# A change to a kernel

A Trainium2 kernel in Tile. Each change is traced through the code before it is run; then its result is given, and at the end why.

## The inputs

From the reference program:

~~~python
D_MODEL = 2048
BATCH = 1
SEQ = 512
DEPTH = 1
D_MIX = D_MODEL
NSA_WIDTH = D_MIX // 2
NSA_HEAD_DIM = 64
NSA_HEADS = NSA_WIDTH // NSA_HEAD_DIM
NSA_KV_HEADS = 4
NSA_GROUP = NSA_HEADS // NSA_KV_HEADS
NSA_KV_WIDTH = NSA_KV_HEADS * NSA_HEAD_DIM
CMP_BLOCK = 32
CMP_STRIDE = 16
CMP_HIDDEN = 4 * NSA_HEAD_DIM
SEL_BLOCK = 64
SEL_TOP = 8
SEL_BONUS = 1.0e4
WINDOW = 512
Q_BLOCK = 128
HGRN_WIDTH = D_MIX - NSA_WIDTH
HGRN_HEAD_DIM = 128
HGRN_HEADS = HGRN_WIDTH // HGRN_HEAD_DIM
HGRN_CHUNK = 64
EPS = 1e-6
NEG_INF = -1e30
IN_SPLITS = [NSA_WIDTH] + [NSA_KV_WIDTH] * 6 + [3 * NSA_HEADS, NSA_WIDTH] + [HGRN_WIDTH] * 4
D_IN = sum(IN_SPLITS)
kernel_name = "hymba_nsa_hgrn2_layer"
_drawn_inputs = setup_inputs
def setup_inputs(seed: int = 0) -> dict:
    key = jax.random.key(seed)
    ks = jax.random.split(key, 16)
    nrm = lambda k, shape, s: jax.random.normal(k, shape, dtype=jnp.float32) * s
    gain = lambda k, shape: 1.0 + nrm(k, shape, 0.02)
    return {
        "x": nrm(ks[0], (BATCH, SEQ, D_MODEL), 1.0),
        "norm_in": gain(ks[1], (DEPTH, D_MODEL)),
        "w_in": nrm(ks[2], (DEPTH, D_MODEL, D_IN), D_MODEL ** -0.5),
        "cmp_pe_k": nrm(ks[3], (DEPTH, CMP_BLOCK, NSA_HEAD_DIM), 0.1),
        "cmp_w1_k": nrm(ks[4], (DEPTH, CMP_BLOCK * NSA_HEAD_DIM, CMP_HIDDEN), (CMP_BLOCK * NSA_HEAD_DIM) ** -0.5),
        "cmp_w2_k": nrm(ks[5], (DEPTH, CMP_HIDDEN, NSA_HEAD_DIM), CMP_HIDDEN ** -0.5),
        "cmp_pe_v": nrm(ks[6], (DEPTH, CMP_BLOCK, NSA_HEAD_DIM), 0.1),
        "cmp_w1_v": nrm(ks[7], (DEPTH, CMP_BLOCK * NSA_HEAD_DIM, CMP_HIDDEN), (CMP_BLOCK * NSA_HEAD_DIM) ** -0.5),
        "cmp_w2_v": nrm(ks[8], (DEPTH, CMP_HIDDEN, NSA_HEAD_DIM), CMP_HIDDEN ** -0.5),
        "lower_bounds": nrm(ks[9], (DEPTH + 1, HGRN_WIDTH), 0.1),
        "nsa_out_norm": gain(ks[10], (DEPTH, NSA_WIDTH)),
        "hgrn_out_norm": gain(ks[11], (DEPTH, HGRN_WIDTH)),
        "w_out": nrm(ks[12], (DEPTH, D_MIX, D_MODEL), D_MIX ** -0.5),
        "final_norm": gain(ks[13], (D_MODEL,)),
    }
def setup_inputs(seed=0):
    import zlib
    import numpy as np
    out = dict(_drawn_inputs(seed))
    spreads = {}
    factors = {'norm_in': 2.769,
     'cmp_pe_k': 8.0,
     'nsa_out_norm': 32.608,
     'hgrn_out_norm': 31.459,
     'final_norm': 7.692,
     'cmp_pe_v': 4.57}
    for name, (base, spread) in spreads.items():
        noise = np.random.default_rng([zlib.crc32(name.encode()), seed]).standard_normal(out[name].shape)
        drawn = base * np.exp(spread * noise) if base else spread * noise
        out[name] = __import__('jax').numpy.asarray(drawn.astype(out[name].dtype))
    for name, factor in factors.items():
        out[name] = (out[name] * factor).astype(out[name].dtype)
    return out
~~~

## The kernel

This version passes the check below.

~~~python
from contextlib import ExitStack
import numpy as np
import concourse.bass as bass
import concourse.tile as tile
from concourse import mybir
from concourse._compat import with_exitstack
from concourse.masks import make_identity
FP32 = mybir.dt.float32
F32R = mybir.dt.float32r
I32 = mybir.dt.int32
AF = mybir.ActivationFunctionType
ALU = mybir.AluOpType
AX = mybir.AxisListType
P = 128
S = 512
D = 2048
NT = S // P
NK = D // P
HEADS = 16
GROUPS = 4
DH = 64
HH = 8
EPS = 1e-6
BIG = 1e30
WCOLS = 1024
WBUF = 10
NSLAB = 38
PJ = 4
AHEAD = 2
FILL = (62, 62.5, 62, 41)
KWB = 4
EVA = "AD"
C_Q, C_KC, C_VC, C_KS, C_VS, C_KW, C_VW, C_GT, C_ZA = 0, 1024, 1280, 1536, 1792, 2048, 2304, 2560, 2608
C_QH, C_FH, C_IH, C_ZH = 3632, 4656, 5680, 6704
@with_exitstack
def hymba_layer(ctx: ExitStack, tc: tile.TileContext, x, norm_in, w_in, pe_k, w1_k, w2_k,
                pe_v, w1_v, w2_v, lower_bounds, nsa_norm, hgrn_norm, w_out, final_norm, out):
    nc = tc.nc
    x2 = x.rearrange("b t d -> (b t) d")
    out2 = out.rearrange("b t d -> (b t) d")
    w_in2 = w_in.rearrange("l d c -> (l d) c")
    w_out2 = w_out.rearrange("l d c -> (l d) c")
    const = ctx.enter_context(tc.tile_pool(name="const", bufs=1))
    big = ctx.enter_context(tc.tile_pool(name="big", bufs=1))
    slab = ctx.enter_context(tc.tile_pool(name="slab", bufs=NSLAB))
    small = ctx.enter_context(tc.tile_pool(name="small", bufs=2))
    psum = ctx.enter_context(tc.tile_pool(name="psum", bufs=1, space=bass.MemoryType.PSUM))
    cnt = [0, 0]
    def nm(s):
        cnt[0] += 1
        return f"{s}_{cnt[0]}"
    def sl(dt=FP32):
        return slab.tile([P, 512], dt, name=nm("s"), tag="s")
    def b8(tag, dt=FP32):
        return big.tile([P, 2048], dt, name=nm(tag), tag=tag, bufs=1)
    def b4(tag, bufs, dt=FP32):
        return big.tile([P, WCOLS], dt, name=nm(tag), tag=tag, bufs=bufs)
    def pj():
        return psum.tile([P, 512], FP32, name=nm("pj"), tag="pj", bufs=PJ)
    def ps_lp():
        return psum.tile([P, 512], FP32, name=nm("lp"), tag="lp", bufs=2)
    def ps_tp():
        return psum.tile([P, 512], FP32, name=nm("tp"), tag="tp", bufs=1)
    def ps_ot():
        return psum.tile([P, 512], FP32, name=nm("ot"), tag="ot", bufs=1)
    def sm(n, tag, dt=FP32, bufs=2):
        return small.tile([P, n], dt, name=nm(tag), tag=tag, bufs=bufs)
    def run(*gens):
        st = [[g, t, 0.0] for g, t in gens]
        while st:
            e = min(st, key=lambda e: e[2] / e[1])
            try:
                c = next(e[0])
                e[2] = max([o[2] / o[1] for o in st if o is not e]) * e[1] + 1e-6 if c is None else e[2] + c
            except StopIteration:
                st.remove(e)
    def chain(*gens):
        for g in gens:
            yield from g
    def upto(gen, cost):
        while cost > 0:
            c = next(gen, None)
            if c is None:
                return
            cost -= c
            yield c
    ident = const.tile([P, P], FP32, name="ident")
    make_identity(nc, ident)
    def rsqrt(ss, n, inv, tag, bufs=2):
        a = sm(n, tag + "a", bufs=bufs)
        nc.vector.tensor_scalar(a, ss, inv, EPS, ALU.mult, ALU.add)
        yi = sm(n, tag + "i", I32, bufs=bufs)
        nc.vector.tensor_scalar(yi, a.bitcast(I32), 1, None, ALU.logical_shift_right)
        nc.vector.tensor_scalar(yi, yi, -1, 0x5F3759DF, ALU.mult, ALU.add)
        y = yi.bitcast(FP32)
        t = sm(n, tag + "t", bufs=bufs)
        for _ in range(3):
            nc.vector.tensor_tensor(t, y, y, ALU.mult)
            nc.vector.tensor_tensor(t, t, a, ALU.mult)
            nc.vector.tensor_scalar(t, t, -0.5, 1.5, ALU.mult, ALU.add)
            nc.vector.tensor_tensor(y, y, t, ALU.mult)
        return y
    warm = const.tile([1, 1], FP32, name="warm")
    nc.vector.memset(warm, 0.0)
    nc.scalar.activation(warm, warm, AF.Exp)
    rows_g = const.tile([16, P], FP32, name="rows_g")
    nc.sync.dma_start(out=rows_g, in_=norm_in.rearrange("l (k d) -> (l k) d", d=P))
    def load_raw(src, k0, kt, c0, c, eng=None):
        raw = b4("w", WBUF)[:, 0:kt * c].rearrange("p (k c) -> p k c", k=kt)
        (eng or nc.sync).dma_start(out=raw, in_=src[k0 * P:(k0 + kt) * P, c0:c0 + c].rearrange("(k p) c -> p k c", p=P))
        return raw
    FIRST = ((0, 2), (2, 2), (4, 4), (8, 4), (12, 4))
    xt, first_w = [], []
    for k0, kt in FIRST:
        cs = slice(k0 * P, (k0 + kt) * P)
        first_w.append(load_raw(w_in2, k0, kt, C_KC, 256))
        if kt == 2:
            w = b4("w", WBUF).rearrange("p (t c) -> p t c", t=NT)
            nc.sync.dma_start(out=w, in_=x2[:, cs].rearrange("(t p) c -> p t c", p=P))
            xt.append([w[:, t, :] for t in range(NT)])
        else:
            xt.append([sl() for _ in range(NT)])
            for t in range(NT):
                nc.sync.dma_start(out=xt[-1][t], in_=x2[t * P:(t + 1) * P, cs])
    rows = const.tile([64, P], FP32, name="rows")
    for r0, src in ((0, lower_bounds.rearrange("l (h d) -> (l h) d", d=P)),
                    (16, pe_k.rearrange("l (u i) d -> (l u) (i d)", i=2)),
                    (32, pe_v.rearrange("l (u i) d -> (l u) (i d)", i=2)),
                    (48, nsa_norm.rearrange("l (h d) -> (l h) d", d=P)),
                    (56, hgrn_norm.rearrange("l (h d) -> (l h) d", d=P))):
        nc.sync.dma_start(out=rows[r0:r0 + src.shape[0], :], in_=src)
    colp = ps_tp()
    nc.tensor.transpose(colp[:, 0:16], rows_g, ident[0:16, 0:16])
    col = const.tile([P, 80], FP32, name="col")
    nc.vector.tensor_copy(col[:, 0:16], colp[:, 0:16])
    hT = [[], []]
    for q in range(4):
        for part, tag in enumerate(("hh", "hl")):
            v = b8(f"{tag}{q}", F32R).rearrange("p (k t) -> p k t", k=4)
            hT[part] += [v[:, k, :] for k in range(4)]
    def split(src_ps, g, hi, lo):
        nc.scalar.mul(hi, src_ps, g)
        nc.vector.scalar_tensor_tensor(lo, src_ps, g, hi.bitcast(FP32), ALU.mult, ALU.subtract)
    def x_turn(c):
        k0, kt = FIRST[c]
        for k in range(kt):
            kk = k0 + k
            tps = (ps_lp, ps_tp, pj, ps_lp, ps_ot, pj)[kk % 6]()
            for t in range(NT):
                nc.tensor.transpose(tps[:, t * P:(t + 1) * P], xt[c][t][:, k * P:(k + 1) * P], ident)
            split(tps, col[:, kk:kk + 1], hT[0][kk], hT[1][kk])
    ss_in = const.tile([P, NT, 5], FP32, name="ss_in")
    def x_squares(c):
        n = FIRST[c][1] * P
        for t in range(NT):
            junk = sl()
            nc.scalar.activation(junk[:, 0:n], xt[c][t], AF.Square, accum_out=ss_in[:, t, c:c + 1])
    rs = const.tile([P, 2, NT], FP32, name="rs")
    rs_bc = const.tile([P, 512], FP32, name="rs_bc")
    def x_norm():
        ss = sm(NT, "ss")
        nc.vector.tensor_reduce(ss, ss_in, AX.X, ALU.add)
        nc.vector.tensor_copy(rs[:, 0, :], rsqrt(ss, NT, 1.0 / D, "rx"))
        nc.vector.tensor_scalar(rs[:, 1, :], rs[:, 0, :], 0.5, None, ALU.mult)
        bp = ps_tp()
        for t in range(NT):
            nc.tensor.transpose(bp[:, t * P:(t + 1) * P], rs[:, 0, t:t + 1].broadcast_to([P, P]), ident)
        nc.scalar.copy(rs_bc, bp)
    lbt = const.tile([P, 4, 8], FP32, name="lbt")
    lbB, lbA = lbt[:, 1], lbt[:, 3]
    def consts():
        colp = ps_tp()
        nc.tensor.transpose(colp[:, 0:64], rows, ident[0:64, 0:64])
        nc.vector.tensor_copy(col[:, 16:80], colp[:, 0:64])
        l0, l1 = col[:, 16:24], col[:, 24:32]
        mx = lbt[:, 0]
        nc.vector.tensor_tensor(mx, l0, l1, ALU.max)
        nc.vector.tensor_tensor(lbt[:, 1], l0, mx, ALU.subtract)
        nc.vector.tensor_tensor(lbt[:, 2], l1, mx, ALU.subtract)
        nc.scalar.activation(lbt[:, 1:3], lbt[:, 1:3], AF.Exp)
        nc.vector.tensor_tensor(lbt[:, 2], lbt[:, 2], lbt[:, 1], ALU.add)
        nc.vector.reciprocal(lbt[:, 2], lbt[:, 2])
        nc.vector.tensor_tensor(lbt[:, 0], lbt[:, 1], lbt[:, 2], ALU.mult)
        nc.vector.tensor_scalar(lbB, lbt[:, 0], -0.5, 0.5, ALU.mult, ALU.add)
        nc.vector.tensor_scalar(lbA, lbt[:, 0], 0.5, 0.5, ALU.mult, ALU.add)
    dist = const.tile([P, 512], FP32, name="dist")
    nc.gpsimd.iota(dist, pattern=[[-1, 512]], base=384, channel_multiplier=1,
                   allow_small_or_imprecise_dtypes=True)
    mbias = const.tile([P, 512], FP32, name="mbias")
    nc.gpsimd.memset(mbias, 0.0)
    nc.gpsimd.affine_select(out=mbias, in_=mbias, pattern=[[-1, 512]], compare_op=ALU.is_ge,
                            fill=BIG, base=384, channel_multiplier=1)
    distc = const.tile([P, NT, 32], FP32, name="distc")
    nc.gpsimd.iota(distc, pattern=[[P, NT], [-16, 32]], base=-31, channel_multiplier=1,
                   allow_small_or_imprecise_dtypes=True)
    maskc = const.tile([P, NT, 32], FP32, name="maskc")
    nc.gpsimd.memset(maskc, 0.0)
    nc.gpsimd.affine_select(out=maskc, in_=maskc, pattern=[[P, NT], [-16, 32]], compare_op=ALU.is_ge,
                            fill=BIG, base=-31, channel_multiplier=1)
    keepc = const.tile([P, NT, 32], FP32, name="keepc")
    nc.gpsimd.memset(keepc, 1.0)
    nc.gpsimd.affine_select(out=keepc, in_=keepc, pattern=[[P, NT], [-16, 32]], compare_op=ALU.is_ge,
                            fill=0.0, base=-31, channel_multiplier=1)
    hmf = [sl(), sl()]
    hmask = const.tile([P, 8, 128], I32, name="hmask")
    for m in hmf:
        nc.gpsimd.memset(m, 1.0)
    def window(v, h, step, lo, width):
        nc.gpsimd.affine_select(out=v, in_=v, pattern=[[0, 2], [-step, P // step], [0, h]], compare_op=ALU.is_ge,
                                fill=0.0, base=-lo, channel_multiplier=1)
        nc.gpsimd.affine_select(out=v, in_=v, pattern=[[0, 2], [step, P // step], [0, h]], compare_op=ALU.is_ge,
                                fill=0.0, base=lo + width - 1, channel_multiplier=-1)
    for mi, (h, step, lo, width) in enumerate([(1, 2, 0, 1), (2, 4, 0, 2), (4, 8, 2, 2), (4, 8, 0, 2),
                                               (8, 16, 0, 8), (16, 32, 8, 8), (16, 32, 0, 8)]):
        v = hmf[mi // 4][:, (mi % 4) * P:(mi % 4 + 1) * P]
        window(v.rearrange("p (j b h) -> p j b h", j=2, h=h), h, step, lo, width)
    for i in range(2):
        nc.gpsimd.tensor_copy(hmask[:, 4 * i:4 * i + 4, :].rearrange("p a b -> p (a b)"), hmf[i])
    def load_w(src, k0, kt, c0, c, wt=None, raw=None):
        if raw is None:
            raw = load_raw(src, k0, kt, c0, c)
        if wt is None:
            wt = (b4("w", WBUF, F32R), b4("w", WBUF, F32R))
        hi, lo = [w[:, 0:kt * c].rearrange("p (k c) -> p k c", k=kt) for w in wt]
        nc.scalar.copy(hi, raw)
        nc.vector.tensor_tensor(lo, raw, hi.bitcast(FP32), ALU.subtract)
        return hi, lo
    def first_proj(acc):
        acc += [pj(), pj()]
        nf = len(FIRST)
        def prepare(c):
            w = load_w(w_in2, FIRST[c][0], FIRST[c][1], C_KC, 256, raw=first_w[c])
            x_turn(c)
            return w
        w = prepare(0)
        for c, (k0, kt) in enumerate(FIRST):
            hi, lo = w
            for j in range(2):
                js = slice(j * P, (j + 1) * P)
                for k in range(kt):
                    kk = k0 + k
                    hh, hl = hT[0][kk], hT[1][kk]
                    nc.tensor.matmul(acc[j], hi[:, k, js], hh, start=kk == 0, stop=False)
                    nc.tensor.matmul(acc[j], hi[:, k, js], hl, start=False, stop=False)
                    nc.tensor.matmul(acc[j], lo[:, k, js], hh, start=False, stop=kk == NK - 1)
                if j == 0:
                    if c + 1 < nf:
                        w = prepare(c + 1)
                    x_squares(c)
    def proj_fm(acc, c0, c):
        n = c // P
        kt = min(8, WCOLS // c)
        acc += [pj() for _ in range(n)]
        mm = 0.215 * 3
        for k0 in range(0, NK, kt):
            hi, lo = load_w(w_in2, k0, kt, c0, c)
            for j in range(n):
                for k in range(kt):
                    kk = k0 + k
                    hh, hl = hT[0][kk], hT[1][kk]
                    wh, wl = hi[:, k, j * P:(j + 1) * P], lo[:, k, j * P:(j + 1) * P]
                    nc.tensor.matmul(acc[j], wh, hh, start=kk == 0, stop=False)
                    nc.tensor.matmul(acc[j], wh, hl, start=False, stop=False)
                    nc.tensor.matmul(acc[j], wl, hh, start=False, stop=kk == NK - 1)
                    if k % 4 == 3 or k == kt - 1:
                        yield mm * (k % 4 + 1)
    def proj_tm(acc, src, aT, c0, c, done=None):
        kt = WCOLS // c
        acc += [pj() for _ in range(NT)]
        mm = 0.215 * 3 * c / 512
        groups = [[(k0, min(kt, NK - k0))] for k0 in range(0, NK, kt)]
        if len(groups) > 2:
            groups[-2:] = [groups[-2] + groups[-1]]
        for gr in groups:
            end = sum(gr[-1])
            while end > len(aT[0]):
                yield None
            ws = [load_w(src, k0, n, c0, c) for k0, n in gr]
            for t in range(NT):
                o = acc[t][:, 0:c]
                for (k0, n), (hi, lo) in zip(gr, ws):
                    for k in range(n):
                        kk = k0 + k
                        ah, al = aT[0][kk][:, t * P:(t + 1) * P], aT[1][kk][:, t * P:(t + 1) * P]
                        nc.tensor.matmul(o, ah, hi[:, k, :], start=kk == 0, stop=False)
                        nc.tensor.matmul(o, al, hi[:, k, :], start=False, stop=False)
                        nc.tensor.matmul(o, ah, lo[:, k, :], start=False, stop=kk == NK - 1)
                if done is not None and end == NK:
                    done(t, acc[t])
                yield mm * (end - gr[0][0])
    kc_hi = const.tile([P, P], F32R, name="kc_hi")
    kc_lo = const.tile([P, P], F32R, name="kc_lo")
    vc_bd = [sl() for _ in range(2)]
    for v in vc_bd:
        nc.gpsimd.memset(v, 0.0)
    def blocks(acc, pcol):
        kv = []
        for j in range(2):
            f = sl()
            nc.vector.tensor_tensor(f, acc[j], rs_bc, ALU.mult)
            e, o = sl(), sl()
            nc.sync.dma_start(out=e[0:64, :], in_=f[0:64, :])
            nc.sync.dma_start(out=e[64:128, 0:511], in_=f[0:64, 1:512])
            nc.sync.dma_start(out=o[0:64, :], in_=f[64:128, :])
            nc.sync.dma_start(out=o[64:128, 0:511], in_=f[64:128, 1:512])
            kv += [e, o]
        blk = [sl() for _ in range(4)]
        for uq in range(4):
            b4_ = blk[uq].rearrange("p (u g n) -> p u g n", u=4, g=4)
            nc.gpsimd.memset(b4_[:, :, :, 31:32], 0.0)
            pe = col[:, pcol + uq * 4:pcol + uq * 4 + 4].unsqueeze(2).broadcast_to([P, 4, 31])
            for g in range(4):
                src = kv[g].rearrange("p (n u two) -> p u n two", u=8, two=2)
                n0 = uq // 2
                sv = src[:, (uq % 2) * 4:(uq % 2) * 4 + 4, n0:n0 + 31, 0]
                nc.vector.tensor_tensor(b4_[:, :, g, 0:31], sv, pe, ALU.add)
        return blk
    def compress(blk, w1, w2, is_k):
        w1h = []
        for u0 in range(0, 16, 4):
            w = b4("w", WBUF).rearrange("p (u c) -> p u c", u=4)
            nc.sync.dma_start(out=w, in_=w1[0, u0 * P:(u0 + 4) * P, :].rearrange("(u p) c -> p u c", p=P))
            w1h.append(w)
            if u0 == 0:
                w2t = sl()[:, 0:256].rearrange("p (f a d) -> p f a d", f=2, a=2)
                for a in range(2 if is_k else 1):
                    nc.sync.dma_start(out=w2t[:, :, a, :], in_=w2[0].rearrange("(f p) d -> p f d", p=P))
                h1p = [ps_lp(), ps_lp()]
            for u in range(u0, u0 + 4):
                for hf in range(2):
                    nc.tensor.matmul(h1p[hf][:, 0:P], w[:, u % 4, hf * P:(hf + 1) * P],
                                     blk[u // 4][:, (u % 4) * P:(u % 4 + 1) * P], start=u == 0, stop=u == 15)
            yield 1.7
        h1 = sl()
        a, b = h1[:, 0:256], h1[:, 256:512]
        for hf in range(2):
            nc.scalar.copy(a[:, hf * P:(hf + 1) * P], h1p[hf][:, 0:P])
        nc.vector.tensor_tensor(b, a, a, ALU.mult)
        nc.vector.tensor_scalar(b, b, 0.044715, 1.0, ALU.mult, ALU.add)
        nc.vector.tensor_tensor(b, b, a, ALU.mult)
        nc.scalar.activation(b, b, AF.Tanh, scale=float(np.sqrt(2.0 / np.pi)))
        nc.vector.scalar_tensor_tensor(b, b, 1.0, a, ALU.add, ALU.mult)
        yield 1.0
        cp = ps_tp()
        if is_k:
            for hf in range(2):
                nc.tensor.matmul(cp[:, 0:P], w2t[:, hf].rearrange("p a d -> p (a d)"), b[:, hf * P:(hf + 1) * P],
                                 start=hf == 0, stop=hf == 1)
            nc.scalar.mul(kc_hi, cp[:, 0:P], 0.5)
            nc.vector.scalar_tensor_tensor(kc_lo, cp[:, 0:P], 0.5, kc_hi.bitcast(FP32), ALU.mult, ALU.subtract)
        else:
            br = [sl(), sl()]
            for hf in range(2):
                nc.scalar.copy(br[hf].rearrange("p (g r n) -> p g r n", g=4, r=4),
                               b[:, hf * P:(hf + 1) * P].rearrange("p (g n) -> p g n", g=4).unsqueeze(2)
                               .broadcast_to([P, 4, 4, 32]))
            yield 0.5
            for g in range(4):
                for hf in range(2):
                    nc.tensor.matmul(cp[:, g * DH:(g + 1) * DH], br[hf][:, g * P:(g + 1) * P], w2t[:, hf, 0, :],
                                     start=hf == 0, stop=hf == 1)
            for r in range(4):
                pr = slice(r * 32, (r + 1) * 32)
                for i in range(2):
                    dst = vc_bd[i].rearrange("p (g c) -> p g c", g=2)[pr, :, r * DH:(r + 1) * DH]
                    src = cp[pr, i * P:(i + 1) * P].rearrange("p (g d) -> p g d", g=2)
                    if i:
                        nc.vector.tensor_scalar(dst, src, 0.5, None, ALU.mult)
                    else:
                        nc.scalar.mul(dst, src, 0.5)
        yield 0.5
    def split_dma(acc_ps, scale, dsts):
        f, hi, lo = sl(), sl(F32R), sl(F32R)
        nc.vector.scalar_tensor_tensor(f, acc_ps, scale, rs_bc, ALU.mult, ALU.mult)
        nc.scalar.copy(hi, f)
        nc.vector.tensor_tensor(lo, f, hi.bitcast(FP32), ALU.subtract)
        for dst, half_, part, half in dsts:
            src = (hi, lo)[part]
            nc.sync.dma_start(out=dst[half_ * 64:half_ * 64 + 64, :].bitcast(FP32),
                              in_=src[half * 64:half * 64 + 64, :].bitcast(FP32))
    kd = [[None, None] for _ in range(GROUPS)]
    q2 = [None] * HEADS
    def make_kd(g2, b):
        acc = []
        yield from proj_fm(acc, (C_KS, C_KW)[b] + g2 * P, P)
        if b == 0:
            t = [sl(F32R) for _ in range(4)]
            v = t
        else:
            t = [small.tile([P, 544], F32R, name=nm("kw"), tag="kw", bufs=KWB) for _ in range(4)]
            v = [a[:, 32:544] for a in t]
            for i in range(4):
                g = 2 * g2 + i // 2
                src = (kc_hi, kc_lo)[i % 2]
                nc.gpsimd.tensor_copy(t[i][:, 0:32], src[:, g * 32:(g + 1) * 32].bitcast(FP32))
        split_dma(acc[0], 1.0, [(v[0], 0, 0, 0), (v[0], 1, 0, 0), (v[1], 0, 1, 0), (v[1], 1, 1, 0),
                                (v[2], 0, 0, 1), (v[2], 1, 0, 1), (v[3], 0, 1, 1), (v[3], 1, 1, 1)])
        kd[2 * g2][b], kd[2 * g2 + 1][b] = t[0:2], t[2:4]
    def make_q(p):
        acc = []
        yield from proj_fm(acc, C_Q + p * P, P)
        qe, qo = sl(F32R), sl(F32R)
        split_dma(acc[0], -DH ** -0.5, [(qe, 0, 0, 0), (qe, 1, 1, 0), (qo, 0, 0, 1), (qo, 1, 1, 1)])
        q2[2 * p], q2[2 * p + 1] = qe, qo
    v_tok = [sl() for _ in range(NT)]
    gates = const.tile([P, NT, 48], FP32, name="gates")
    def vs_done(t, acc):
        nc.scalar.mul(v_tok[t][:, 0:256], acc[:, 0:256], rs[:, 0, t:t + 1])
    def vw_done(t, acc):
        nc.scalar.mul(v_tok[t][:, 256:512], acc[:, 0:256], rs[:, 0, t:t + 1])
        nc.scalar.activation(gates[:, t, :], acc[:, 256:304], AF.Tanh, scale=rs[:, 1, t:t + 1])
        nc.vector.tensor_scalar(gates[:, t, :], gates[:, t, :], 0.5, 0.5, ALU.mult, ALU.add)
    o_nsa = [None] * 8
    ycs = {}
    def slope(h):
        return float(np.float32(2.0 ** (-8.0 * (h + 1) / 16)))
    def head_setup(h):
        g, r = h // 4, h % 4
        if h % 2 == 0:
            o_nsa[h // 2] = sl()
        if r == 0:
            ycs[g] = sl()
        yv = ycs[g].rearrange("p (i r n) -> p i r n", i=4, r=4)[:, :, r, :]
        nc.gpsimd.tensor_scalar(yv, distc, slope(h), None, ALU.mult)
        nc.gpsimd.tensor_tensor(yv, yv, maskc, ALU.add)
        bias = sl()
        nc.vector.scalar_tensor_tensor(bias, dist, slope(h), mbias, ALU.mult, ALU.add)
        return {"h": h, "yv": yv, "bias": bias, "ls": sm(8, "ls", bufs=3), "pt": [[None] * 3 for _ in range(2)]}
    def scores(e, i, b):
        h, yv = e["h"], e["yv"]
        n = (i + 1) * P
        qs = q2[h][:, i * P:(i + 1) * P]
        kh, kl = kd[h // 4][b]
        lp = ps_lp()
        w = 32 if b == 1 and i < 3 else 0
        f = 0 if b == 0 or i < 3 else 32
        nc.tensor.matmul(lp[:, 0:n + w], qs, kh[:, f:f + n + w], start=True, stop=False)
        nc.tensor.matmul(lp[:, 0:n + w], qs, kl[:, f:f + n + w], start=False, stop=True)
        if b == 1 and i == 0:
            q3 = q2[h][:, 3 * P:4 * P]
            nc.tensor.matmul(lp[:, 160:192], q3, kh[:, 0:32], start=True, stop=False)
            nc.tensor.matmul(lp[:, 160:192], q3, kl[:, 0:32], start=False, stop=True)
        y = sl()
        mn = sm(1, "mn", bufs=6)
        nc.vector.tensor_tensor_reduce(out=y[:, 0:n], in0=e["bias"][:, 384 - i * P:512], in1=lp[:, w:w + n],
                                       scale=1.0, scalar=3e38, op0=ALU.add, op1=ALU.min, accum_out=mn)
        if b == 1 and i == 0:
            nc.vector.tensor_tensor(yv[:, 0:4:3, :], yv[:, 0:4:3, :],
                                    lp[:, 0:320].rearrange("p (a c) -> p a c", a=2)[:, :, 0:32], ALU.add)
        elif w:
            nc.vector.tensor_tensor(yv[:, i, :], yv[:, i, :], lp[:, 0:32], ALU.add)
        nc.scalar.activation(y[:, 0:n], y[:, 0:n], AF.Exp, bias=mn, scale=-1.0,
                             accum_out=e["ls"][:, 2 * i + b:2 * i + b + 1])
        return y
    def flip(e, i, b, y):
        n = (i + 1) * P
        pt = e["pt"]
        tps = pj()
        for j in range(i + 1):
            nc.tensor.transpose(tps[:, j * P:(j + 1) * P], y[:, j * P:(j + 1) * P], ident)
        if i % 2 == 0:
            for c in range(1 + i // 2):
                pt[b][i // 2 + c] = sl()
        pa_, pb_, pc_ = pt[b]
        if i == 0:
            parts = [(pa_[:, 0:P], tps[:, 0:P])]
        elif i == 1:
            parts = [(pa_[:, P:3 * P], tps[:, 0:2 * P])]
        else:
            q0 = (i - 2) * P
            parts = [(pb_.rearrange("p (j c) -> p j c", j=2)[:, :, q0:q0 + P],
                      tps[:, 0:2 * P].rearrange("p (j c) -> p j c", j=2)),
                     (pc_[:, q0:q0 + (i - 1) * P], tps[:, 2 * P:n])]
        for dst, src in parts:
            cnt[1] += 1
            if EVA[cnt[1] % len(EVA)] == "A":
                nc.scalar.copy(dst, src)
            else:
                nc.vector.tensor_copy(dst, src)
    def weigh(e, i):
        g = e["h"] // 4
        if i == 1:
            e["ot"] = ps_ot()
            steps = [(0, 0, 0, 2), (1, 0, 2, 1)]
        else:
            steps = [(0, 1, 0, 2), (1, 1, 2, 2), (2, 2, 0, 2), (3, 2, 2, 1)]
        for j, pi, o0, w in steps:
            q0 = (i + 1 - w) * P
            for b in range(2):
                nc.tensor.matmul(e["ot"][b * 64:(b + 1) * 64, q0:(i + 1) * P],
                                 v_tok[j][:, b * 256 + g * DH:b * 256 + (g + 1) * DH],
                                 e["pt"][b][pi][:, o0 * P:(o0 + w) * P], start=j == 0, stop=j == i,
                                 skip_group_check=True)
    def head_out(e):
        h, ls = e["h"], e["ls"]
        ots = sl()
        nc.scalar.copy(ots, e["ot"])
        nc.vector.reciprocal(ls, ls)
        lsv = ls.rearrange("p (i b) -> p i b", b=2)
        nc.vector.tensor_tensor(lsv, lsv, gates[:, :, 3 * h + 1:3 * h + 3], ALU.mult)
        yield 0.1
        otk = ps_tp()
        for i in range(NT):
            nc.tensor.transpose(otk[:, i * P:(i + 1) * P], ots[:, i * P:(i + 1) * P], ident)
        tmp = sl()
        nc.vector.tensor_tensor(tmp.rearrange("p (a d) -> p a d", d=DH), otk.rearrange("p (a d) -> p a d", d=DH),
                                ls.unsqueeze(2).broadcast_to([P, 8, DH]), ALU.mult)
        t4 = tmp.rearrange("p (i b d) -> p i b d", i=4, b=2)
        oc = o_nsa[h // 2].rearrange("p (i r d) -> p i r d", i=4, r=2)[:, :, h % 2, :]
        nc.gpsimd.tensor_tensor(oc, t4[:, :, 0, :], t4[:, :, 1, :], ALU.add)
        yield 0.5
    def attention():
        units = [(h, i, b) for h in range(HEADS) for i in range(NT) for b in range(2)]
        es, ys_, late = {}, {}, []
        def step(gen):
            return next(gen, None)
        for u in range(len(units) + AHEAD):
            if u < len(units):
                h, i, b = units[u]
                while q2[h] is None or kd[h // 4][b] is None:
                    yield None
                if h not in es:
                    es[h] = head_setup(h)
                ys_[u] = scores(es[h], i, b)
                yield (0.24, 0.24, 0.33, 0.44)[i]
            v = u - AHEAD
            if v >= 0:
                h, i, b = units[v]
                flip(es[h], i, b, ys_.pop(v))
                yield 0.11 * (i + 1)
                if late:
                    c = next(late[0], None)
                    if c is None:
                        late.pop(0)
                    else:
                        yield c
                if b == 1 and i % 2 == 1:
                    if i == 3:
                        weigh(es[h], 1)
                        weigh(es[h], 3)
                        yield 2.5
                        late.append(head_out(es.pop(h)))
                        if h % 4 == 3:
                            late.append(attn_cmp(h // 4))
        for g in late:
            yield from g
    def attn_cmp(g):
        yc = ycs[g]
        yv = yc.rearrange("p (i r n) -> p i r n", i=4, r=4)
        y3 = yc.rearrange("p (a n) -> p a n", n=32)
        mn = sm(16, "cmn")
        nc.vector.tensor_reduce(mn, y3, AX.X, ALU.min)
        nc.vector.tensor_tensor(y3, y3, mn.unsqueeze(2).broadcast_to([P, 16, 32]), ALU.subtract)
        nc.scalar.activation(yc, yc, AF.Exp, scale=-1.0)
        nc.vector.tensor_tensor(yv, yv, keepc.unsqueeze(2).broadcast_to([P, 4, 4, 32]), ALU.mult)
        lsum = sm(16, "cls")
        nc.vector.tensor_reduce(lsum, y3, AX.X, ALU.add)
        nc.vector.tensor_scalar(lsum, lsum, 1e-30, None, ALU.max)
        nc.vector.reciprocal(lsum, lsum)
        gc = gates[:, :, 12 * g:12 * g + 12].rearrange("p i (r b) -> p i r b", b=3)
        l4 = lsum.rearrange("p (i r) -> p i r", i=4)
        nc.vector.tensor_tensor(l4, l4, gc[:, :, :, 0], ALU.mult)
        nc.vector.tensor_tensor(y3, y3, lsum.unsqueeze(2).broadcast_to([P, 16, 32]), ALU.mult)
        yield 0.5
        tps = ps_tp()
        for i in range(NT):
            nc.tensor.transpose(tps[:, i * P:(i + 1) * P], yc[:, i * P:(i + 1) * P], ident)
        pct = sl()
        nc.scalar.copy(pct, tps)
        yield 0.5
        vb = vc_bd[g // 2][:, (g % 2) * 256:(g % 2 + 1) * 256]
        for i0 in range(0, NT, 2):
            ocp = ps_tp()
            for i in range(2):
                nc.tensor.matmul(ocp[:, i * 256:(i + 1) * 256], pct[:, (i0 + i) * P:(i0 + i + 1) * P], vb,
                                 start=True, stop=True)
            for pr in range(2):
                oc = o_nsa[2 * g + pr].rearrange("p (i c) -> p i c", i=4)[:, i0:i0 + 2, :]
                nc.vector.tensor_tensor(oc, oc, ocp.rearrange("p (i c) -> p i c", i=2)[:, :, pr * P:(pr + 1) * P],
                                        ALU.add)
            yield 0.9
    o_h = [None] * HH
    def hgrn_head(hh, x0, f, vt):
        k, qp = sl(), sl()
        nc.vector.tensor_scalar(f, f, lbB[:, hh:hh + 1], lbA[:, hh:hh + 1], ALU.mult, ALU.add)
        nc.vector.tensor_scalar(k, f, -1.0, 1.0, ALU.mult, ALU.add)
        for jp in range(2):
            nc.vector.tensor_tensor(qp[:, jp * 256:(jp + 1) * 256].rearrange("p (j t) -> p j t", j=2), x0[jp][:, :, 0:P],
                                    f[:, jp * 256:(jp + 1) * 256].rearrange("p (j t) -> p j t", j=2), ALU.mult)
        tt = sl()
        dg = sl()
        yield 0.2
        lv = {"t": f, "off": 0, "h": 1}
        def tot():
            nb = 512 // lv["h"]
            return lv["t"][:, lv["off"]:lv["off"] + nb].rearrange("p (b two) -> p b two", two=2)
        def halves(a, h, side):
            return a.rearrange("p (b two h) -> p b two h", two=2, h=h)[:, :, side, :]
        def right2(a, jp, h):
            return a[:, jp * 256:(jp + 1) * 256].rearrange("p (j b two h) -> p j b two h",
                                                           j=2, two=2, h=h)[:, :, :, 1, :]
        def bc(col_, h):
            return col_.unsqueeze(2).broadcast_to([P, 256 // h, h])
        def up_q():
            h = lv["h"]
            v = halves(qp, h, 1)
            nc.vector.tensor_tensor(v, v, bc(tot()[:, :, 0], h), ALU.mult)
        def up_k():
            h = lv["h"]
            v = halves(k, h, 0)
            nc.vector.tensor_tensor(v, v, bc(tot()[:, :, 1], h), ALU.mult)
        def up_t():
            h = lv["h"]
            tv = tot()
            nb = 512 // h
            off = 0 if h == 1 else lv["off"] + nb
            nc.vector.tensor_tensor(tt[:, off:off + nb // 2], tv[:, :, 0], tv[:, :, 1], ALU.mult)
            lv.update(t=tt, off=off, h=2 * h)
        def mm192(x, sections):
            for jp in range(2):
                lp = ps_lp()
                for j in range(2):
                    jj = 2 * jp + j
                    nc.tensor.matmul(lp[:, j * 192:(j + 1) * 192], k[:, jj * P:(jj + 1) * P], x[jp][:, j, :],
                                     start=True, stop=True)
                lv3 = lp[:, 0:384].rearrange("p (j c) -> p j c", j=2)
                for c, w, mi, h in sections:
                    src = lv3[:, :, c:c + w]
                    if mi is None:
                        nc.vector.tensor_tensor(dg[:, jp * 256:(jp + 1) * 256].rearrange("p (j t) -> p j t", j=2),
                                                src, ident.unsqueeze(1).broadcast_to([P, 2, P]), ALU.mult)
                    else:
                        nc.vector.copy_predicated(
                            right2(dg, jp, h), hmask[:, mi, :].rearrange("p (j b h) -> p j b h", j=2, h=h),
                            src.rearrange("p j (b h) -> p j b h", h=h))
        for jp in range(2):
            nc.gpsimd.tensor_copy(x0[jp][:, :, P:192].unsqueeze(3), right2(qp, jp, 1))
        mm192(x0, [(0, P, None, 1), (P, 64, 0, 1)])
        yield 1.3
        for mi, h in ((1, 2), (4, 8)):
            while lv["h"] < h:
                up_q()
                up_k()
                up_t()
            x = [sl()[:, 0:384].rearrange("p (j c) -> p j c", j=2) for _ in range(2)]
            for jp in range(2):
                nc.scalar.copy(x[jp][:, :, 0:64].rearrange("p j (b h) -> p j b h", h=h), right2(qp, jp, h))
            up_q()
            tb = tot()[:, :, 1].rearrange("p (j c two) -> p j c two", j=4, two=2)[:, :, :, 0]
            for jp in range(2):
                nc.scalar.copy(x[jp][:, :, 64:128].rearrange("p j (b h) -> p j b h", h=2 * h), right2(qp, jp, 2 * h))
                nc.vector.tensor_tensor(
                    x[jp][:, :, 128:192].rearrange("p j (b h) -> p j b h", h=2 * h), right2(qp, jp, 2 * h),
                    tb[:, 2 * jp:2 * jp + 2, :].unsqueeze(3).broadcast_to([P, 2, 32 // h, 2 * h]), ALU.mult)
            mm192(x, [(0, 64, mi, h), (64, 64, mi + 1, 2 * h), (128, 64, mi + 2, 2 * h)])
            up_k()
            up_t()
            yield 1.3
        while lv["h"] < 32:
            up_q()
            up_k()
            up_t()
        lp = ps_tp()
        for j in range(NT):
            for s in range(2):
                b0 = j * P + s * 64
                nc.tensor.matmul(lp[s * 64:s * 64 + 32, j * 32:(j + 1) * 32], k[:, b0:b0 + 32], qp[:, b0 + 32:b0 + 64],
                                 start=True, stop=True)
        d5 = dg.rearrange("p (j a w) -> p j a w", j=4, w=32)
        for s in range(2):
            nc.scalar.copy(d5[s * 64:s * 64 + 32, :, 2 * s + 1, :],
                           lp[s * 64:s * 64 + 32, 0:P].rearrange("p (j w) -> p j w", j=4))
        up_q()
        up_k()
        up_t()
        lp = ps_tp()
        for j in range(NT):
            nc.tensor.matmul(lp[0:64, j * 64:(j + 1) * 64], k[:, j * P:j * P + 64], qp[:, j * P + 64:j * P + 128],
                             start=True, stop=True)
        nc.vector.tensor_copy(dg.rearrange("p (j t) -> p j t", j=4)[0:64, :, 64:128],
                              lp[0:64, 0:256].rearrange("p (j w) -> p j w", j=4))
        up_q()
        up_k()
        up_t()
        yield 1.2
        off = lv["off"]
        tps = ps_tp()
        for j in range(3):
            nc.tensor.transpose(tps[:, j * P:(j + 1) * P], k[:, j * P:(j + 1) * P], ident)
        kt = sl()
        nc.scalar.copy(kt[:, 0:384], tps[:, 0:384])
        yield 0.6
        def v(j):
            return vt[j][:, (hh % 4) * P:(hh % 4 + 1) * P]
        sp = ps_lp()
        for j in range(3):
            nc.tensor.matmul(sp[:, j * P:(j + 1) * P], kt[:, j * P:(j + 1) * P], v(j), start=True, stop=True)
        st = sl()
        nc.scalar.copy(st[:, 0:P], sp[:, 0:P])
        for j in (1, 2):
            nc.vector.scalar_tensor_tensor(st[:, j * P:(j + 1) * P], st[:, (j - 1) * P:j * P], tt[:, off + j:off + j + 1],
                                           sp[:, j * P:(j + 1) * P], ALU.mult, ALU.add)
        yield 0.7
        op = ps_ot()
        for i in range(NT):
            ob = op[:, i * P:(i + 1) * P]
            nc.tensor.matmul(ob, dg[:, i * P:(i + 1) * P], v(i), start=True, stop=i == 0)
            if i:
                nc.tensor.matmul(ob, qp[:, i * P:(i + 1) * P], st[:, (i - 1) * P:i * P], start=False, stop=True)
        o = sl()
        nc.scalar.copy(o, op)
        o_h[hh] = o
        yield 1.5
    hq, hf_, hv = {}, {}, {}
    def hgrn_v(c):
        hv[c] = [sl() for _ in range(NT)]
        def done(t, acc):
            nc.scalar.mul(hv[c][t], acc, rs[:, 0, t:t + 1])
        yield from proj_tm([], w_in2, hT, C_IH + c * 512, 512, done)
    def hgrn_qf(c):
        hq[c], hf_[c] = [], []
        acc = []
        yield from proj_fm(acc, C_QH + c * 256, 256)
        for a in range(2):
            x0 = [sl()[:, 0:384].rearrange("p (j c) -> p j c", j=2) for _ in range(2)]
            for jp in range(2):
                cs = slice(jp * 256, (jp + 1) * 256)
                nc.vector.tensor_tensor(x0[jp][:, :, 0:P], acc[a][:, cs].rearrange("p (j t) -> p j t", j=2),
                                        rs_bc[:, cs].rearrange("p (j t) -> p j t", j=2), ALU.mult)
            hq[c].append(x0)
        acc = []
        yield from proj_fm(acc, C_FH + c * 256, 256)
        for a in range(2):
            f = sl()
            nc.vector.tensor_tensor(f, acc[a], rs_bc, ALU.mult)
            nc.scalar.activation(f, f, AF.Tanh, scale=0.5)
            hf_[c].append(f)
    mT = [[], []]
    def gate_chunk(zc, o_list, nh, sz):
        nh4 = 4 * nh
        d = P // nh
        ss = sm(4 * nh4, "oss")
        for a, o in enumerate(o_list):
            sq = sl()
            nc.scalar.activation(sq, o, AF.Square)
            nc.vector.tensor_reduce(ss[:, a * nh4:(a + 1) * nh4], sq.rearrange("p (a d) -> p a d", a=nh4),
                                    AX.X, ALU.add)
        yield 1.0
        rstd = rsqrt(ss, 4 * nh4, 1.0 / d, "ro")
        r4 = rstd.rearrange("p (a i r) -> p a i r", a=4, i=4)
        nc.vector.tensor_tensor(r4, r4, rs[:, 1, :].unsqueeze(1).unsqueeze(3).broadcast_to([P, 4, 4, nh]), ALU.mult)
        yield 1.0
        if zc < 2:
            m = [[sl(F32R) for _ in range(4)] for _ in range(2)]
        else:
            m = [[t[:, k * 512:(k + 1) * 512] for k in range(4)]
                 for t in (b8(f"hh{zc - 2}", F32R), b8(f"hl{zc - 2}", F32R))]
        def flip_m(a):
            tps = ps_tp()
            for i in range(NT):
                nc.tensor.transpose(tps[:, i * P:(i + 1) * P], o_list[a][:, i * P:(i + 1) * P], ident)
            c = 64 + 4 * zc + a
            split(tps, col[:, c:c + 1], m[0][a], m[1][a])
            mT[0].append(m[0][a])
            mT[1].append(m[1][a])
        for a, o in enumerate(o_list):
            for i in range(NT):
                for r in range(nh):
                    ow = o[:, i * P + r * d:i * P + (r + 1) * d]
                    nc.vector.scalar_tensor_tensor(ow, ow, rstd[:, a * nh4 + i * nh + r:a * nh4 + i * nh + r + 1],
                                                   sz[i][:, a * P + r * d:a * P + (r + 1) * d], ALU.mult, ALU.mult)
            yield 1.5
            if a:
                flip_m(a - 1)
                yield 0.5
        flip_m(3)
    def z_proj(c0, sz):
        def done(t, acc):
            th = sl()
            nc.scalar.activation(th, acc, AF.Tanh, scale=rs[:, 1, t:t + 1])
            nc.vector.scalar_tensor_tensor(th, th, 1.0, acc, ALU.add, ALU.mult)
            sz.append(th)
        yield from proj_tm([], w_in2, hT, c0, 512, done)
    KC, VC = [], []
    with tc.manual_schedule(engines={mybir.EngineType.PE, mybir.EngineType.Activation, mybir.EngineType.DVE}):
        first_proj(KC)
    consts()
    x_norm()
    kblk = blocks(KC, 32)
    run((proj_fm(VC, C_VC, 256), 1))
    run((proj_tm([], w_in2, hT, C_VS, 256, vs_done), 21), (compress(kblk, w1_k, w2_k, True), 10))
    vblk = blocks(VC, 48)
    run((chain(proj_tm([], w_in2, hT, C_VW, 304, vw_done), make_kd(0, 0), make_kd(0, 1), make_q(0)), 56),
        (compress(vblk, w1_v, w2_v, False), 20))
    fill = [make_q(1), make_q(2), make_kd(1, 0), make_q(3), make_kd(1, 1)] + [make_q(p) for p in range(4, 8)]
    run((attention(), 160), (chain(*fill, hgrn_qf(0)), 135))
    run((hgrn_v(0), 41))
    sz = [[] for _ in range(4)]
    fill = chain(hgrn_qf(1), hgrn_v(1), hgrn_qf(2), hgrn_qf(3), z_proj(C_ZA, sz[0]), z_proj(C_ZA + 512, sz[1]))
    for c, t in enumerate(FILL):
        run((chain(*[hgrn_head(2 * c + a, hq[c][a], hf_[c][a], hv[c // 2]) for a in range(2)]), 17),
            (upto(fill, t), t))
    run((fill, 41), (gate_chunk(0, o_nsa[0:4], 2, sz[0]), 10.5))
    run((z_proj(C_ZH, sz[2]), 41), (gate_chunk(1, o_nsa[4:8], 2, sz[1]), 10.5))
    run((z_proj(C_ZH + 512, sz[3]), 41), (gate_chunk(2, o_h[0:4], 1, sz[2]), 10.5))
    ys = [[None] * 4 for _ in range(NT)]
    yss = const.tile([P, NT, 5], FP32, name="yss")
    fns = []
    def out_done(c):
        def done(t, acc):
            y = sl()
            nc.sync.dma_start(out=y, in_=x2[t * P:(t + 1) * P, c * 512:(c + 1) * 512])
            nc.vector.tensor_tensor(y, y, acc, ALU.add)
            junk = sl()
            nc.scalar.activation(junk, y, AF.Square, accum_out=yss[:, t, c:c + 1])
            nc.gpsimd.tensor_tensor(y, y, fns[c], ALU.mult)
            ys[t][c] = y
        return done
    def last_weights(lo, hi):
        for i in range(lo, hi):
            if i < 4:
                if i % 2 == 0:
                    pair = b8(f"hh{2 + i // 2}", F32R), b8(f"hl{2 + i // 2}", F32R)
                wt = [a[:, (i % 2) * 1024:(i % 2 + 1) * 1024] for a in pair]
            else:
                wt = None
            last_w.append(load_w(w_out2, 2 * i, 2, 1536, 512, wt))
            yield 1.0
    def last_chunk():
        for t in range(NT):
            y, junk = sl(), sl()
            nc.sync.dma_start(out=y, in_=x2[t * P:(t + 1) * P, 1536:2048])
            ys[t][3] = y
            a, pre = sm(3, "la"), sm(1, "lp")
            for h, cs in enumerate((slice(0, 256), slice(256, 512)) if t == NT - 1 else (slice(0, 512),)):
                acc = pj()
                for k in range(NK):
                    ah, al = mT[0][k][:, t * P:(t + 1) * P], mT[1][k][:, t * P:(t + 1) * P]
                    hi, lo = [w[:, k % 2, cs] for w in last_w[k // 2]]
                    nc.tensor.matmul(acc[:, cs], ah, hi, start=k == 0, stop=False)
                    nc.tensor.matmul(acc[:, cs], al, hi, start=False, stop=False)
                    nc.tensor.matmul(acc[:, cs], ah, lo, start=False, stop=k == NK - 1)
                nc.vector.tensor_tensor(y[:, cs], y[:, cs], acc[:, cs], ALU.add)
                nc.scalar.activation(junk[:, cs], y[:, cs], AF.Square, accum_out=yss[:, t, 3 + h:4 + h])
                last = 3 + h
            nc.vector.tensor_reduce(pre, yss[:, t, 0:last], AX.X, ALU.add)
            nc.vector.tensor_scalar(pre, pre, 1.0 / D, EPS, ALU.mult, ALU.add)
            v, g, u = [a[:, i:i + 1] for i in range(3)]
            nc.vector.tensor_scalar(v, yss[:, t, last:last + 1], 1.0 / D, pre, ALU.mult, ALU.add)
            nc.vector.tensor_scalar(g.bitcast(I32), v.bitcast(I32), 1, None, ALU.logical_shift_right)
            nc.vector.tensor_scalar(g.bitcast(I32), g.bitcast(I32), -1, 0x5F3759DF, ALU.mult, ALU.add)
            nc.vector.tensor_scalar(v, v, -0.5, None, ALU.mult)
            for _ in range(3):
                nc.vector.scalar_tensor_tensor(u, g, g, v, ALU.mult, ALU.mult)
                nc.vector.scalar_tensor_tensor(g, u, 1.5, g, ALU.add, ALU.mult)
            for c in (1, 0, 2, 3):
                y = ys[t][c]
                if c == 3:
                    nc.vector.scalar_tensor_tensor(y, y, g, fns[3], ALU.mult, ALU.mult)
                elif c == 1:
                    nc.vector.tensor_scalar(y, y, g, None, ALU.mult)
                else:
                    nc.scalar.mul(y, y, g)
                nc.sync.dma_start(out=out2[t * P:(t + 1) * P, c * 512:(c + 1) * 512], in_=y)
    last_w = []
    for c in range(3):
        f = sl()
        nc.sync.dma_start(out=f, in_=final_norm.unsqueeze(0)[:, c * 512:(c + 1) * 512].partition_broadcast(P))
        fns.append(f)
        p = proj_tm([], w_out2, mT, c * 512, 512, out_done(c))
        if c == 0:
            run((p, 41), (gate_chunk(3, o_h[4:8], 1, sz[3]), 17))
        elif c == 1:
            run((p, 1))
        else:
            f = sl()
            nc.sync.dma_start(out=f, in_=final_norm.unsqueeze(0)[:, 1536:2048].partition_broadcast(P))
            fns.append(f)
            run((p, 41), (last_weights(0, 4), 5))
            run((last_weights(4, 8), 1))
    last_chunk()
_INS = ["x", "norm_in", "w_in", "cmp_pe_k", "cmp_w1_k", "cmp_w2_k", "cmp_pe_v", "cmp_w1_v", "cmp_w2_v",
        "lower_bounds", "nsa_out_norm", "hgrn_out_norm", "w_out", "final_norm"]
_OUTS = [((1, S, D), "float32")]
def kernel(**inputs):
    import concourse.bacc as _bacc
    from concourse.bass_utils import run_bass_kernel_spmd as _run
    nc = _bacc.Bacc("TRN2", target_bir_lowering=False, num_devices=1)
    arrays, args = {}, []
    for name in _INS:
        a = np.ascontiguousarray(inputs[name])
        arrays[f"in_{name}_dram"] = a
        args.append(nc.dram_tensor(f"in_{name}_dram", a.shape, mybir.dt.from_np(a.dtype), kind="ExternalInput").ap())
    for i, (shape, dtype) in enumerate(_OUTS):
        dt = mybir.dt.from_np(np.dtype(dtype))
        args.append(nc.dram_tensor(f"out_{i}_dram", shape, dt, kind="ExternalOutput").ap())
    with tile.TileContext(nc) as tc:
        hymba_layer(tc, *args)
    r = _run(nc, [arrays], core_ids=[0])
    return r.results[0]["out_0_dram"]
~~~

## The check

Each version is built for the chip and then run in the instruction-level simulator with its race detector on. The run must end, and the outputs must be finite and agree with the reference within bounds. A version can fail by a data race, a semaphore race, a deadlock, NaN or inf, wrong values, a read of memory that it has not written, or a refusal by the build. The simulator fills memory that was never written with NaN and refuses most reads of bytes that still belong to an earlier tile. Tile gives a tile its slot at its first write; tiles of one tag take their slots in the order in which the code first writes them, while other ready work may be reordered; a deadlock over slots is found when the kernel is built.

## Change 1, to the kernel above

~~~diff
--- before.py
+++ after.py
@@ -30,6 +30,7 @@
 FILL = (62, 62.5, 62, 41)
 KWB = 4
 EVA = "AD"
+WARM = 6
 C_Q, C_KC, C_VC, C_KS, C_VS, C_KW, C_VW, C_GT, C_ZA = 0, 1024, 1280, 1536, 1792, 2048, 2304, 2560, 2608
 C_QH, C_FH, C_IH, C_ZH = 3632, 4656, 5680, 6704
 @with_exitstack
@@ -101,27 +102,36 @@
             nc.vector.tensor_tensor(y, y, t, ALU.mult)
         return y
     warm = const.tile([1, 1], FP32, name="warm")
+    rs_bc = const.tile([P, 512], FP32, name="rs_bc")
+    nc.vector.memset(rs_bc[:, 0:P], 0.0)
     nc.vector.memset(warm, 0.0)
-    nc.scalar.activation(warm, warm, AF.Exp)
     rows_g = const.tile([16, P], FP32, name="rows_g")
-    nc.sync.dma_start(out=rows_g, in_=norm_in.rearrange("l (k d) -> (l k) d", d=P))
     def load_raw(src, k0, kt, c0, c, eng=None):
         raw = b4("w", WBUF)[:, 0:kt * c].rearrange("p (k c) -> p k c", k=kt)
         (eng or nc.sync).dma_start(out=raw, in_=src[k0 * P:(k0 + kt) * P, c0:c0 + c].rearrange("(k p) c -> p k c", p=P))
         return raw
-    FIRST = ((0, 2), (2, 2), (4, 4), (8, 4), (12, 4))
+    FIRST = ((0, 1), (1, 1), (2, 2), (4, 4), (8, 4), (12, 4))
     xt, first_w = [], []
     for k0, kt in FIRST:
         cs = slice(k0 * P, (k0 + kt) * P)
-        first_w.append(load_raw(w_in2, k0, kt, C_KC, 256))
-        if kt == 2:
-            w = b4("w", WBUF).rearrange("p (t c) -> p t c", t=NT)
+        if k0 == 0:
+            first_w.append(load_raw(w_in2, k0, kt, C_KC, 256, nc.scalar))
+        if kt <= 2:
+            w = b4("w", WBUF)[:, 0:NT * kt * P].rearrange("p (t c) -> p t c", t=NT)
             nc.sync.dma_start(out=w, in_=x2[:, cs].rearrange("(t p) c -> p t c", p=P))
             xt.append([w[:, t, :] for t in range(NT)])
         else:
             xt.append([sl() for _ in range(NT)])
             for t in range(NT):
                 nc.sync.dma_start(out=xt[-1][t], in_=x2[t * P:(t + 1) * P, cs])
+        if k0:
+            first_w.append(load_raw(w_in2, k0, kt, C_KC, 256, nc.scalar if kt <= 2 else nc.sync))
+        else:
+            nc.sync.dma_start(out=rows_g, in_=norm_in.rearrange("l (k d) -> (l k) d", d=P))
+    nc.scalar.activation(warm, warm, AF.Exp)
+    zp = ps_ot()
+    for i in range(WARM):
+        nc.tensor.matmul(zp[:, 0:P], rs_bc[:, 0:P], rs_bc[:, 0:P], start=True, stop=True)
     rows = const.tile([64, P], FP32, name="rows")
     for r0, src in ((0, lower_bounds.rearrange("l (h d) -> (l h) d", d=P)),
                     (16, pe_k.rearrange("l (u i) d -> (l u) (i d)", i=2)),
@@ -149,14 +159,13 @@
             for t in range(NT):
                 nc.tensor.transpose(tps[:, t * P:(t + 1) * P], xt[c][t][:, k * P:(k + 1) * P], ident)
             split(tps, col[:, kk:kk + 1], hT[0][kk], hT[1][kk])
-    ss_in = const.tile([P, NT, 5], FP32, name="ss_in")
+    ss_in = const.tile([P, NT, 6], FP32, name="ss_in")
     def x_squares(c):
         n = FIRST[c][1] * P
         for t in range(NT):
             junk = sl()
             nc.scalar.activation(junk[:, 0:n], xt[c][t], AF.Square, accum_out=ss_in[:, t, c:c + 1])
     rs = const.tile([P, 2, NT], FP32, name="rs")
-    rs_bc = const.tile([P, 512], FP32, name="rs_bc")
     def x_norm():
         ss = sm(NT, "ss")
         nc.vector.tensor_reduce(ss, ss_in, AX.X, ALU.add)
@@ -847,13 +856,12 @@
             nc.vector.tensor_scalar(pre, pre, 1.0 / D, EPS, ALU.mult, ALU.add)
             v, g, u = [a[:, i:i + 1] for i in range(3)]
             nc.vector.tensor_scalar(v, yss[:, t, last:last + 1], 1.0 / D, pre, ALU.mult, ALU.add)
-            nc.vector.tensor_scalar(g.bitcast(I32), v.bitcast(I32), 1, None, ALU.logical_shift_right)
-            nc.vector.tensor_scalar(g.bitcast(I32), g.bitcast(I32), -1, 0x5F3759DF, ALU.mult, ALU.add)
+            nc.vector.tensor_scalar(g, v, -0.5, None, ALU.pow)
             nc.vector.tensor_scalar(v, v, -0.5, None, ALU.mult)
-            for _ in range(3):
+            for _ in range(1):
                 nc.vector.scalar_tensor_tensor(u, g, g, v, ALU.mult, ALU.mult)
                 nc.vector.scalar_tensor_tensor(g, u, 1.5, g, ALU.add, ALU.mult)
-            for c in (1, 0, 2, 3):
+            for c in (1, 0, 3, 2):
                 y = ys[t][c]
                 if c == 3:
                     nc.vector.scalar_tensor_tensor(y, y, g, fns[3], ALU.mult, ALU.mult)
@@ -861,7 +869,8 @@
                     nc.vector.tensor_scalar(y, y, g, None, ALU.mult)
                 else:
                     nc.scalar.mul(y, y, g)
-                nc.sync.dma_start(out=out2[t * P:(t + 1) * P, c * 512:(c + 1) * 512], in_=y)
+                q = nc.scalar if t == NT - 1 and c == 2 else nc.sync
+                q.dma_start(out=out2[t * P:(t + 1) * P, c * 512:(c + 1) * 512], in_=y)
     last_w = []
     for c in range(3):
         f = sl()
~~~

### Trace

**Step 1. The diff, hunk by hunk.**
- `WARM = 6`: a new loop count.
- `rs_bc` moves to the top and its columns 0:128 are set to 0. The Exp warm-up and the `rows_g` load move later.
- `FIRST` grows from 5 to 6 chunks, `(0,1),(1,1),(2,2),(4,4),(8,4),(12,4)`. The x loads for `kt <= 2` use tag "w" (`WBUF = 10`). The first three weight loads go out on `nc.scalar`.
- `zp = ps_ot()` with six matmuls into `zp[:, 0:P]`.
- `ss_in` goes from [P,4,5] to [P,4,6].
- `last_chunk`: `ALU.pow` replaces the integer seed, one Newton pass replaces three, order `(1, 0, 3, 2)`, and one store goes to `nc.scalar`.

**Step 2. Warm-up matmuls.** The reads are `rs_bc[:, 0:P]`, written by `nc.vector.memset(rs_bc[:, 0:P], 0.0)` under that same name before the loop. Both operands are FP32 [128,128] in SBUF, and the output is 512 bytes per partition in one bank. Each matmul has `start=True`, which overwrites. Nothing reads `zp`. The next "ot" tile is that of `x_turn` at kk = 4, whose bank follows the release of `zp`. The later full write `nc.scalar.copy(rs_bc, bp)` covers all 512 columns before `blocks` reads them, and Tile tracks its order after the matmul reads. Nothing is left unwritten here.

**Step 3. Moved loads and shapes.** `rows_g` is written by its DMA inside the k0 == 0 branch, before the transpose into `colp`. For kt = 1, the x view is `[:, 0:512]` as (t=4, c=128), and `xt[c][t][:, 0:128]` fits. The weight view is `[:, 0:256]` as (1, 256). For kt = 2 it is 4·2·128 = 1024 columns, the whole tile. Chunks cover kk 0, 1, 2–3, 4–7, 8–11, 12–15, which makes 16 in all. `start=kk == 0` and `stop=kk == NK - 1` still land once each per accumulator. List order also holds: each trip appends exactly one entry to `first_w`.

**Step 4. `ss_in`.** `x_squares(c)` runs for c = 0..5 and four values of t, so it fills all 24 columns before the reduce over X. The tile grows by 16 bytes per partition, too little to matter.

**Step 5. Slots of tag "w". Does the prefix still leave room?** In the old code the loads took raw0, x0, raw1, x1, raw2, raw3, raw4, which is 7 tiles. Then hi0 and lo0 made 9 and hi1 made 10. lo1 was the 11th, and it could take raw0, whose last reader is lo0's subtract.

The new order of first writes is:
1. raw0
2. x0
3. x1
4. raw1
5. x2
6. raw2
7. raw3
8. raw4
9. raw5

The (2,2) chunk also takes the `kt <= 2` branch, so three x tiles and six raws stand before `first_proj`. `prepare(0)` calls `load_w`, with `wt` None, so it asks for two more. hi0, by `nc.scalar.copy(hi, raw)`, is the tenth. lo0, by `nc.vector.tensor_tensor(lo, raw, hi.bitcast(FP32), ALU.subtract)`, is the eleventh and needs a released slot.

**Step 6. Which of the ten can be released before lo0?**
- raw0 is an input of the lo0 subtract itself, so its release follows that instruction.
- raw1..raw5 are read by later `load_w` calls, whose own hi and lo tiles stand behind lo0 in the tag's order.
- hi0 is read by lo0 and by the matmuls of chunk 0.
- x1 and x2 are read by `x_turn(1)`, `x_turn(2)` and their squares, all later.
- x0 is read by the transposes of `x_turn(0)` and by `x_squares(0)`.

Only x0 does not depend on lo0 by data. The question is whether `x_squares(0)` can run first.

**Step 7. The path to x0's release.** In `first_proj`, trip c = 0, j = 0 issues the matmuls, then `w = prepare(c + 1)`, then `x_squares(c)`. The Activation order is therefore hi0 copy, split multiply for kk 0, hi1 copy, split multiply for kk 1, then the four squares of x0. The call stands under `tc.manual_schedule(engines={PE, Activation, DVE})`. Its definition is not printed; its name and engine list indicate that these three engines keep the written order. Under that order, the squares stand behind the hi1 copy. hi1 is the twelfth "w" tile and cannot take a slot before lo0 takes one.

The cycle is: lo0 waits for x0's slot, x0 waits for `x_squares(0)`, `x_squares(0)` stands behind hi1 on Activation, and hi1 stands behind lo0. DVE is held at lo0 too, so the low split of kk 0 and the matmul with `hl` cannot run either. The transposes alone do not free x0.

Could the loads be delayed to help? The raw5 DMA is written before hi0 in code, and tiles of one tag are first written in that order, so holding it back only holds back hi0. Moving loads to another queue changes no count.

**Step 8. Middle and last trips.** A middle trip such as `prepare(3)` would find raw0..raw2, x0, x1 and the earlier hi/lo pairs releasable. `prepare(5)` would be easier still. The shortage exists only at the start, which does not help because the start is never passed.

**Step 9. The tail.** `tensor_scalar(g, v, -0.5, None, ALU.pow)` takes an FP32 [P,1] column in SBUF, and v = mean square + 1e-6 is positive. The Trainium skill does not say how `pow` is rounded. One Newton step, g(1.5 − 0.5·v·g²), refines it and uses the old v scaled afterwards, as before. In `(1, 0, 3, 2)` every `ys[t][c]` is still scaled once before its store. The store on `nc.scalar` for t = 3, c = 2 reads y after `nc.scalar.mul`, and Tile supplies the semaphore. No fault is found there.

**Step 10. Weighing.** The one serious finding is the slot count: nine preloaded "w" tiles plus hi0 fill all ten slots, and lo0 needs an eleventh that only work behind it can free. With the three engines in written order this holds on every schedule, and the build should meet it as a slot deadlock before any value is computed. The remaining doubt is the unseen `manual_schedule`: if Activation could hoist `x_squares(0)`, x0 would be freed. The forecast is a deadlock.

Verdict before the run: it deadlocks (chance of passing: 7 in 100).

### Result

The version deadlocked.

~~~text
DeadlockException: Deadlock detected!
Tile w_43_206 (needed by I-208, InstTensorTensor from kernel.py::235) is waiting for a slot of tag 'w' of pool 'big' (bufs=10); all of that tag's slots are held by w_11_101, w_16_111, w_1_80, w_21_121, w_2_82, w_3_85, w_42_205, w_4_87, w_5_89, w_6_91.
If the tiles on a line above must be live at the same time, raise bufs= for their tag or give some of them another tag.
  line 906, in kernel: with tile.TileContext(nc) as tc:
~~~

## Trying a fix

Steps 5 to 7 found this: w_43_206 is lo0; w_42_205 and nine preloads, w_1_80 to w_21_121, hold bufs=10. A repair can take x0 and x1 out of tag "w"; removing one only moves the deadlock to lo1. Each is exactly one 512-column slab.

~~~diff
--- before.py
+++ after.py
@@ -118,5 +118,5 @@
             first_w.append(load_raw(w_in2, k0, kt, C_KC, 256, nc.scalar))
         if kt <= 2:
-            w = b4("w", WBUF)[:, 0:NT * kt * P].rearrange("p (t c) -> p t c", t=NT)
+            w = (sl() if kt == 1 else b4("w", WBUF)).rearrange("p (t c) -> p t c", t=NT)
             nc.sync.dma_start(out=w, in_=x2[:, cs].rearrange("(t p) c -> p t c", p=P))
             xt.append([w[:, t, :] for t in range(NT)])
~~~

Seven preloads remain; hi0, lo0 and hi1 make ten, and lo1 takes raw0's slot after lo0. Then hi2 takes raw1's, and lo2 one freed by chunk 0's matmuls. Slabs early on hold fourteen x tiles and two masks of 38, so junk tiles fit, and no pool grows. The remaining risks are the unseen manual schedule and the `ALU.pow` seed at the tail, which the deadlock hid; both look small. Chance of passing: 88 in 100.

The patched version was refused by the build.

~~~text
DOES NOT COMPILE: (TensorScalarPtr: I-9359)Source Kernel "kernel:"File "kernel.py",line 859 [INTERNAL_ERROR] [NCC_IXCG864] ISA check failed
 6# 0x00005609F6AF059B in bin/walrus_driver
[cut]
~~~

### A second try, on top of the first

The first fault is gone: no slot deadlock is reported, the build reaches code generation, and a fault the deadlock hid now shows. The message names TensorScalarPtr I-9359 at line 859 with NCC_IXCG864, ISA check failed. The tail hunk begins at 856 with `pre`; 857 is `v, g, u`, 858 the `v` sum, and 859 the `ALU.pow` seed. The dump is cut and gives no reason, but single-operation forms with `ALU.mult` already build, so the pow operation is the likely objection. The repair must supply a seed from accepted operations: the original integer shift and `0x5F3759DF` pair. That seed is off by up to about 3.4%, and one Newton step leaves about 0.17%, so the loop needs its three passes again. No other `ALU.pow` is printed.

~~~diff
--- before.py
+++ after.py
@@ -857,7 +857,8 @@
             v, g, u = [a[:, i:i + 1] for i in range(3)]
             nc.vector.tensor_scalar(v, yss[:, t, last:last + 1], 1.0 / D, pre, ALU.mult, ALU.add)
-            nc.vector.tensor_scalar(g, v, -0.5, None, ALU.pow)
+            nc.vector.tensor_scalar(g.bitcast(I32), v.bitcast(I32), 1, None, ALU.logical_shift_right)
+            nc.vector.tensor_scalar(g.bitcast(I32), g.bitcast(I32), -1, 0x5F3759DF, ALU.mult, ALU.add)
             nc.vector.tensor_scalar(v, v, -0.5, None, ALU.mult)
-            for _ in range(1):
+            for _ in range(3):
                 nc.vector.scalar_tensor_tensor(u, g, g, v, ALU.mult, ALU.mult)
                 nc.vector.scalar_tensor_tensor(g, u, 1.5, g, ALU.add, ALU.mult)
~~~

The seed and its three passes are the lines that passed before the change, with the same tiles and order, so the refused instruction disappears and accuracy returns. Slot counts are untouched, and the earlier patch stays. The remaining risks are the warm-up matmuls, the six-chunk start, the output order and the scalar-queue store; Tile orders each by its accesses, so little risk is left. Chance of passing: 92 in 100.

The patched version passed the check.

The run passes with both patches in place: the slot cycle and the refused instruction are gone, though nothing was run on a chip. For the check the patch cures both faults, giving up the `ALU.pow` seed and one-pass loop. "needs its three passes again" is unproven: a second pass would by arithmetic leave about 5e-6, and one or two were not run. In the first try, "removing one only moves the deadlock to lo1" does not follow from the printed code. With eight preloads hi1 could take raw0's slot, and the j = 1 matmuls of chunk 0 need neither lo1 nor work that stands behind it in PE's written order, so they could free hi0 and lo0 for lo1. A version with only one tile moved was not run. That try's slab count also leaves out the two `vc_bd` tiles, which are cleared before `first_proj`: the early tiles are up to eighteen of 38. No run tested the warm-up, output order or scalar-queue store alone.

## Why change 1 failed

Tile gives a tile its slot at its first write, and tiles of one tag are first written in code order. A first write that finds every slot held therefore needs a release by work that does not stand behind it. Before the change seven preloads stood ahead of `first_proj`. The eleventh "w" tile was then lo1, which could take raw0's slot once lo0 was done. With nine preloads the eleventh is lo0 itself, and no slot can be freed without work that stands behind it.

The second fault was hidden until the build could order the instructions. An instruction must also pass the compiler back end's ISA check. The refused line, `nc.vector.tensor_scalar(g, v, -0.5, None, ALU.pow)`, does not pass it in this build. The integer shift with `0x5F3759DF` had stood in its place and does pass. The message names the line but not the field it objects to, so the operation is the likely reason rather than a stated one.

On a chip. The build stops while the instructions are being ordered, so no program exists and nothing reaches a chip.

The trace in hindsight. Steps 5 to 7 decided the slot count, and their recount of nine preloads, hi0 and lo0 holds.

Step 6 is false at "Only x0 does not depend on lo0 by data": the transposes and squares that read x1 and x2 need no lo0 data either. Written order on PE and Activation holds x0, x1 and x2.

Step 7 rested on the unprinted `manual_schedule`. The deadlock fits written order there, and answers the doubt left in step 10 about an early `x_squares(0)`.

Step 9 weighed the rounding of `pow` but not whether the build would accept the instruction. Its "No fault is found there" is refuted by the first try's run. The patched version passes with the integer seed.

To carry over. When a change splits preloads into more tiles of one tag, count those live before the first hi/lo pair and check that each first write that finds the slots full can get one released by work that does not wait for that write, whether by data, by slot order or by its engine's written order. A deadlock can hide a later refusal: check that each newly used operation is accepted by the build, not only that its arithmetic is right.
